# A change to a kernel

A Trainium2 kernel in raw Bass. Each change is traced through the code before it is run; then its result is given, and at the end why.

## The inputs

From the reference program:

~~~python
D_MODEL = 1024
BATCH = 1
SEQ = 256
DEPTH = 2
CHUNK = 64
Q_BLOCK = 128
N_A_LAYERS = DEPTH // 2
N_B_LAYERS = DEPTH - N_A_LAYERS
DIFF_HEAD_DIM = 64
DIFF_V_DIM = 2 * DIFF_HEAD_DIM
DIFF_HEADS = D_MODEL // DIFF_V_DIM
DIFF_WIDTH = DIFF_HEADS * DIFF_V_DIM
MLA_NOPE_DIM = 128
MLA_ROPE_DIM = 64
MLA_V_DIM = 128
MLA_HEADS = D_MODEL // MLA_V_DIM
MLA_Q_RANK = 384
MLA_KV_RANK = 256
ROPE_BASE = 10000.0
N_EXPERTS = 32
N_GROUPS = 8
TOP_K = 2
EXPERT_FF = 256
NORM_EPS = 1e-5
DEEPNORM_ALPHA = (2 * DEPTH) ** 0.25
DEEPNORM_BETA = (8 * DEPTH) ** -0.25
kernel_name = 'hybrid_diffattn_mla_moe_deepnorm'
_drawn_inputs = setup_inputs
def setup_inputs(seed: int = 0) -> dict:
    key = jax.random.key(seed)
    ks = jax.random.split(key, 19)
    d = D_MODEL
    def nrm(k, shape, scale):
        return jax.random.normal(k, shape, dtype=jnp.float32) * scale
    return {
        'x': nrm(ks[0], (BATCH, SEQ, d), 1.0),
        'diff_w_qkv': nrm(ks[1], (N_A_LAYERS, d, 3 * DIFF_WIDTH), d ** -0.5),
        'diff_lambda': nrm(ks[2], (N_A_LAYERS, 4, DIFF_HEAD_DIM), 0.1),
        'diff_subln_g': 1.0 + nrm(ks[3], (N_A_LAYERS, DIFF_V_DIM), 0.01),
        'diff_w_o': nrm(ks[4], (N_A_LAYERS, DIFF_WIDTH, d), DEEPNORM_BETA * DIFF_WIDTH ** -0.5),
        'mla_w_kv_a': nrm(ks[5], (d, MLA_KV_RANK + MLA_ROPE_DIM), d ** -0.5),
        'mla_kv_norm_g': 1.0 + nrm(ks[6], (MLA_KV_RANK,), 0.01),
        'mla_w_kv_b': nrm(ks[7], (MLA_KV_RANK, MLA_HEADS * (MLA_NOPE_DIM + MLA_V_DIM)), MLA_KV_RANK ** -0.5),
        'mla_w_q_a': nrm(ks[8], (N_B_LAYERS, d, MLA_Q_RANK), d ** -0.5),
        'mla_q_norm_g': 1.0 + nrm(ks[9], (N_B_LAYERS, MLA_Q_RANK), 0.01),
        'mla_w_q_b': nrm(ks[10], (N_B_LAYERS, MLA_Q_RANK, MLA_HEADS * (MLA_NOPE_DIM + MLA_ROPE_DIM)), MLA_Q_RANK ** -0.5),
        'mla_w_o': nrm(ks[11], (N_B_LAYERS, MLA_HEADS * MLA_V_DIM, d), DEEPNORM_BETA * (MLA_HEADS * MLA_V_DIM) ** -0.5),
        'router_w': nrm(ks[12], (d, N_EXPERTS), d ** -0.5),
        'router_b': nrm(ks[13], (N_EXPERTS,), 0.01),
        'moe_w_gate': nrm(ks[14], (DEPTH, N_EXPERTS, d, EXPERT_FF), d ** -0.5),
        'moe_w_up': nrm(ks[15], (DEPTH, N_EXPERTS, d, EXPERT_FF), d ** -0.5),
        'moe_w_down': nrm(ks[16], (DEPTH, N_EXPERTS, EXPERT_FF, d), DEEPNORM_BETA * EXPERT_FF ** -0.5),
        'ln_g': 1.0 + nrm(ks[17], (DEPTH, 2, d), 0.01),
        'ln_b': nrm(ks[18], (DEPTH, 2, d), 0.01),
    }
def setup_inputs(seed=0):
    import zlib
    import numpy as np
    out = dict(_drawn_inputs(seed))
    spreads = {}
    factors = {'diff_subln_g': 8.0, 'mla_kv_norm_g': 8.0, 'mla_q_norm_g': 8.0}
    for name, (base, spread) in spreads.items():
        noise = np.random.default_rng([zlib.crc32(name.encode()), seed]).standard_normal(out[name].shape)
        drawn = base * np.exp(spread * noise) if base else spread * noise
        out[name] = jnp.asarray(drawn.astype(out[name].dtype))
    for name, factor in factors.items():
        out[name] = (out[name] * factor).astype(out[name].dtype)
    return out
~~~

## The kernel

This version passes the check below. Parts that the changes do not touch are left out, as marked.

~~~python
import math
from contextlib import ExitStack
import numpy as np
import concourse.bass as bass
from concourse import mybir
F32 = mybir.dt.float32
F32R = mybir.dt.float32r
BF16 = mybir.dt.bfloat16
I32 = mybir.dt.int32
ALU = mybir.AluOpType
ACT = mybir.ActivationFunctionType
AX = mybir.AxisListType
P = 128
SEQ = 256
TT = SEQ // P
D = 1024
KD = D // P
# ... lines 18 to 20 left out
HEADS = 8
DH = 64
NOPE, ROPE, KVR, QR = 128, 64, 256, 384
LAMBDA_INIT = 0.8 - 0.6 * math.exp(-0.3 * 0)
MLA_SCALE = (NOPE + ROPE) ** -0.5
EXPERTS, GROUPS, FF = 32, 8, 256
# ... lines 27 to 29 left out
PAIRS = EXPERTS // 2
SLOTS = 3
# ... lines 32 to 34 left out
GU = KD * FF
DN = (FF // P) * D
SLOT = 4 * GU + 2 * DN
CONST = {}
# ... lines 39 to 43 left out
CONSTS = _at
# ... lines 45 to 55 left out
    seen = blocked(lambda q, k: (k // CHUNK) <= (q // CHUNK))
# ... lines 57 to 71 left out
        self.eng, self.sem, self.n = eng, sem, 0
# ... lines 73 to 83 left out
def build(nc, consts, x, diff_w_qkv, diff_lambda, diff_subln_g, diff_w_o, mla_w_kv_a, mla_kv_norm_g, mla_w_kv_b,
          mla_w_q_a, mla_q_norm_g, mla_w_q_b, mla_w_o, router_w, router_b, moe_w_gate, moe_w_up, moe_w_down,
          ln_g, ln_b, out):
    with ExitStack() as ctx:
        def sb(name, shape, dt=F32):
            return ctx.enter_context(nc.sbuf_tensor(name, shape, dt))
        def sb_and_rounded(name, shape):
            t = sb(name, shape)
            size = 4 * int(np.prod(shape[1:]))
# ... lines 93 to 99 stand in the diff
        scratch = sb("scratch", [P, 1920])
        cst = sb("cst", [P, CONSTS])
        tri_b = sb("tri_b", [P, P], BF16)
# ... lines 103 to 106 left out
        subg = sb("subln_g_sb", [P, 1])
# ... lines 108 to 119 left out
        ident, ones = (cst[:, slice(*CONST[n])] for n in ("ident", "ones"))
        dist, mask = (cst[:, slice(*CONST[n])] for n in ("dist", "mask"))
        cos, sin = (cst[:, slice(*CONST[n])].rearrange("p (t f) -> p t f", t=TT) for n in ("cos", "sin"))
        ecol, rowc = (cst[:, slice(*CONST[n])] for n in ("ecol", "rowc"))
# ... lines 124 to 147 stand in the diff
        c_q = work[:, 6144:6912].rearrange("p (t n) -> p t n", t=TT)
        c_kv = work[:, 6912:7424].rearrange("p (t n) -> p t n", t=TT)
# ... lines 150 to 157 left out
        rope_tmp = scratch[:, 1536:1792].rearrange("p (h d) -> p h d", h=HEADS)
        rope_tmp2 = sq_junk[:, 0:256].rearrange("p (h d) -> p h d", h=HEADS)
# ... lines 160 to 166 stand in the diff
        top = work[:, KD * XW + 2 * KD * P:KD * XW + 3 * KD * P]
        rw = work[:, 7680:7936].rearrange("p (k e) -> p k e", k=KD)
# ... lines 169 to 175 left out
        def xs_hi(t, k):
            part, first = (0, 0) if t == 0 else (1 + k // 4, 4 * (k // 4))
# ... lines 178 to 187 left out
        h_sb = scratch[:, 1024:1280]
# ... lines 189 to 204 stand in the diff
        ld_gb = [Phase(sems, {"gb": 32}, n) for n in range(4)]
        cast_ready, zeroed, lam_ready, lam_exp = (sem(n) for n in ("cast_ready", "zeroed", "lam_ready", "lam_exp"))
        totals = {"ps": 4, "sb": KD}
        sems = {n: sem("xt_" + n) for n in totals}
        xt = [Phase(sems, totals, n) for n in range(4)]
        qkv_ps, qkv_act, qkv_dve = sem("qkv_ps"), sem("qkv_act"), sem("qkv_dve")
        totals = {"sc_ps": 2 * HEADS, "sc_read": 2 * HEADS, "mx_ready": 2 * HEADS, "e_ready": 4 * HEADS,
                  "r_ready": HEADS, "e1_scaled": 2 * HEADS, "p_ready": 2 * HEADS, "pt_ps": HEADS, "pt_sb": HEADS,
                  "o_ps": HEADS, "o_sb": HEADS}
        sems = {n: sem(n) for n in totals}
# ... lines 215 to 220 stand in the diff
        ln = [Phase(sems, totals, n) for n in range(4)]
        mq = {n: sem("mla_" + n) for n in (
# ... lines 223 to 230 left out
        sems = {n: sem("moe_" + n) for n in totals}
        mo = [Phase(sems, totals, l) for l in range(2)]
        uses = [len(range(s, PAIRS, SLOTS)) for s in range(SLOTS)]
        sems = [{n: sem(f"ring_{n}{s}") for n in ("gu", "dn")} for s in range(SLOTS)]
        rings = [[Phase(sems[s], {"gu": 64 * uses[s], "dn": 32 * uses[s]}, l) for s in range(SLOTS)]
# ... lines 236 to 239 left out
        dve_chain, act_chain, pool_chain = sem("dve_chain"), sem("act_chain"), sem("pool_chain")
# ... lines 241 to 256 left out
        def routing():
            c, at_ = {}, 0
# ... lines 259 to 266 left out
        def rotate(eng, link, dst, src, t, tmp, heads):
# ... lines 268 to 275 left out
            link(eng.tensor_tensor(tmp, src[:, :, lo], s, ALU.mult))
            return eng.tensor_tensor(dst[:, :, hi], dst[:, :, hi], tmp, ALU.add)
# ... lines 278 to 290 stand in the diff
                        sp.dma_start(slot_gu(s, j)[:, u, :, :],
                                     w[l, i * 2 + j].rearrange("(p k) f -> p k f", k=KD)).then_inc(rings[l][s]["gu"], 16)
            def load_down(l, i, s):
                for j in range(2):
                    sp.dma_start(slot_dn(s, j), moe_w_down[l, i * 2 + j].rearrange("(k p) n -> p k n", p=P))\
                      .then_inc(rings[l][s]["dn"], 16)
            def load_pair(l, i, s):
                load_gate_up(l, i, s)
                load_down(l, i, s)
# ... lines 300 to 313 left out
            def overflow(l):
                with sp.If(overflows(sp, l)):
# ... lines 316 to 325 left out
                    overflow_steps(sp, step)
# ... lines 327 to 337 stand in the diff
            sp.dma_start(qa, mla_w_q_a[0].rearrange("(p k) n -> p k n", k=KD)).then_inc(ld_qa, 16)
            sp.dma_start(kva, mla_w_kv_a.rearrange("(p k) n -> p k n", k=KD)).then_inc(ld_kva, 16)
            sp.wait_ge(*mo[0]("y_ps", 14))
            load_ln(1)
# ... lines 342 to 359 stand in the diff
            sp.wait_ge(*mo[1]("xg_ready", 2 * PAIRS))
            load_ln(3)
            for t in range(TT):
                sp.wait_ge(*ln[3](("x_dve", "x_pool")[t], 1))
# ... lines 364 to 366 left out
        def _(pe):
            def mm(dst, lhsT, rhs, start, stop):
                return pe.matmul(dst, lhsT, rhs, start=start, stop=stop, skip_group_check=True)
            def transpose_x(n):
                for t in range(TT):
                    if n:
                        pe.wait_ge(*ln[n - 1]("norm", (1, 3)[t]))
                    for k in range(KD):
                        at_ = (k % 2) * SEQ + t * P
                        last = pe.transpose(psum[:, 4 + k // 2, at_:at_ + P], xs[:, t, k::KD], ident)
# ... lines 377 to 412 stand in the diff
                pe.wait_ge(qkv_act, 8)
                pe.wait_ge(qkv_dve, 8)
                pe.wait_ge(zeroed, 2)
                def scores(h):
                    if h >= 2:
                        pe.wait_ge(*s("sc_read", 2 * (h - 1)))
                    for c in range(2):
                        bank = psum[:, 2 * (h % 2) + c, :]
                        mm(bank[:, 0:P], qz[:, h, c, 0:P], kT[:, h, 0:P], True, True)
                        mm(bank[:, P:3 * P], qz[:, h, c, P:SEQ], kT[:, h, :], True, True).then_inc(s["sc_ps"], 1)
# ... lines 423 to 430 left out
                def values(h):
# ... lines 432 to 438 left out
                    mm(bank[:, P:SEQ], aT[:, 2 * P:3 * P], v[:, 1, hv], False, True).then_inc(s["o_ps"], 1)
# ... lines 440 to 446 left out
                for b in range(4):
                    pe.wait_ge((on_dve, on_pool)[b // 2], 1)
                    for h in (2 * b, 2 * b + 1):
                        for t in range(TT):
                            a = (h % 2) * SEQ + t * P
# ... lines 452 to 458 stand in the diff
                for t in range(TT):
# ... lines 460 to 490 left out
                for g in range(12):
# ... lines 492 to 497 left out
                    if g < 8:
                        w, src, n = (qb_h, cqT, QR // P) if g < 4 else (kvb_h, ckvT, KVR // P)
# ... lines 500 to 503 left out
                    else:
                        t, half = (g - 8) // 2, (g - 8) % 2
# ... lines 506 to 530 left out
                def scores(h):
# ... lines 532 to 537 left out
                    mm(bank[:, P:3 * P], qrz[:, h, P:SEQ], krT2, False, True).then_inc(s["sc_ps"], 1)
                def transposes(h):
# ... lines 540 to 542 left out
                    for b in range(3):
                        last = pe.transpose(psum[:, 2 + h % 2, b * P:(b + 1) * P], mlg[:, h % 2, b * P:(b + 1) * P],
                                            ident)
                    last.then_inc(s["pt_ps"], 1)
# ... lines 547 to 553 stand in the diff
                    mm(bank[:, P:SEQ], v[:, 1, hv], pT[:, SEQ:3 * P], False, True).then_inc(s["o_ps"], 1)
                scores(0)
                scores(1)
                for h in range(HEADS):
                    transposes(h)
# ... lines 559 to 566 stand in the diff
                pe.wait_ge(ld_rw[l], 16)
# ... lines 568 to 576 left out
                pe.wait_ge(cast_ready, 3)
# ... lines 578 to 688 left out
        def _(act):
            chain = Chain(act, act_chain)
# ... lines 691 to 704 stand in the diff
                    act.activation(ln_sd[:, t:t + 1], ln_mv[:, t, 1:2], ACT.Sqrt, bias=eps[:, :]).then_inc(ln[n]["sd"], 1)
                    cols = (slice(0, D), slice(0, D // 2))[t]
                    act.wait_ge(*ln[n]("rstd", t + 1))
# ... lines 708 to 730 stand in the diff
                nlr = small[:, 24:28].rearrange("p (b q) -> p b q", b=2)
                part = (slice(0, P), slice(P, 3 * P))
# ... lines 733 to 739 left out
                def scale_second(h):
                    act.wait_ge(*s("r_ready", h + 1))
                    for q in range(2):
                        e = lg[:, h % 2, 1, part[q]]
                        act.activation(e, e, ACT.Copy, scale=nlr[:, h % 2, q:q + 1]).then_inc(s["e1_scaled"], 1)
                def out(h):
                    act.wait_ge(*s("o_ps", h + 1))
                    act.copy(o_sb[:, h, :], psum[:, 6 + h % 2, 0:SEQ]).then_inc(s["o_sb"], 1)
                exps(0)
                for h in range(HEADS):
                    scale_second(h)
                    if h + 1 < HEADS:
                        exps(h + 1)
# ... lines 753 to 765 stand in the diff
                for i, (bank, n) in enumerate(((2, QR), (3, QR), (0, KVR), (1, KVR))):
# ... lines 767 to 771 left out
                act.activation(cqT[:, 0, :], psum[:, 4, 0:SEQ], ACT.Copy, scale=qg[:, 0:1]).then_inc(mq["ct_sb"], 1)
                act.activation(cqT[:, 1, :], psum[:, 4, SEQ:], ACT.Copy, scale=qg[:, 1:2]).then_inc(mq["ct_sb"], 1)
# ... lines 774 to 778 left out
                for g in range(0, 12, 2):
                    act.wait_ge(mq["b_ps"], g + 1)
                    src = psum[:, banks[g], :]
# ... lines 782 to 790 left out
                for b in range(2):
                    act.wait_ge(mq["qt_ps"], b + 1)
                    src = psum[0:ROPE, (7, 4)[b], :].rearrange("p (h t) -> p h t", h=2)
# ... lines 794 to 803 left out
                def out(h):
                    act.wait_ge(*s("o_ps", h + 1))
                    act.copy(oT[:, h, :], psum[:, 4 + h % 2, 0:SEQ]).then_inc(s["o_sb"], 1)
                exps(0)
                for h in range(HEADS):
# ... lines 809 to 811 left out
                    if h >= 1:
                        act.wait_ge(*s("o_ps", h))
# ... lines 814 to 819 stand in the diff
                act.wait_ge(*m("lg_ps", 1))
                act.activation(routing()["score"], psum[:, 1, 0:64], ACT.Sigmoid).then_inc(m["score"], 1)
                for part, (t, k0, k1) in zip(hi_parts, hi_of):
                    act.wait_ge(*ln[2 * l](("x_dve", "x_pool")[t], 1))
                    act.copy(part, xs_tiles(t, k0, k1)).then_inc(m["hi_ready"], 1)
                for k in range(0, KD, 2):
                    act.wait_ge(*m("sort_ps", k + 1))
                    act.copy(xsT[:, k, 0:NSLOT], psum[:, k, :]).then_inc(m["sort_act"], 1)
# ... lines 828 to 859 left out
            with nc.allow_non_contiguous_dma(reason="norm scales as columns, once"):
                act.dma_start(subg[:, :], diff_subln_g[0].rearrange("(p a) -> p a", a=1)).then_inc(ld_misc, 16)
                act.dma_start(qg[:, :], mla_q_norm_g[0].rearrange("(k p) -> p k", p=P)).then_inc(ld_misc, 16)
                act.dma_start(kvg[:, :], mla_kv_norm_g.rearrange("(k p) -> p k", p=P)).then_inc(ld_misc, 16)
                for col, w in ((gcol, ln_g), (bcol, ln_b)):
                    act.dma_start(col[:, :, :], w.rearrange("l j (p k) -> p (l j) k", k=KD)[:, 0:3, :])\
                       .then_inc(ld_misc, 16)
            diff_attention()
            layer_norm(0)
            act.wait_ge(ld_misc, 16 * MISC)
# ... lines 870 to 876 left out
        def _(dve):
            chain = Chain(dve, dve_chain)
# ... lines 879 to 892 stand in the diff
                    chain(dve.scalar_tensor_tensor(out=xs[:, t, :], in0=xs[:, t, :], scalar=ALPHA,
                                                   in1=psum[:, 2 * t:2 * t + 2, :].rearrange("p b n -> p (b n)"),
                                                   op0=ALU.mult, op1=ALU.add))
                def statistics(t):
                    for c in range(2):
                        chain(dve.bn_stats(ln_stats[:, t, c, :], xs[:, t, c * 512:(c + 1) * 512]))
                    dve.bn_aggr(ln_mv[:, t, :], ln_stats[:, t, :, :].rearrange("p c s -> p (c s)"))\
                       .then_inc(ln[n]["var"], 1)
                def scales(t):
                    dve.wait_ge(*ln[n]("sd", t + 1))
                    chain(dve.reciprocal(ln_rstd[:, t:t + 1], ln_sd[:, t:t + 1]))
                    dve.tensor_scalar(ln_nb[:, t:t + 1], ln_mv[:, t, 0:1], ln_rstd[:, t:t + 1], -1.0, ALU.mult,
                                      ALU.mult).then_inc(ln[n]["rstd"], 1)
# ... lines 906 to 911 left out
                dve.wait_ge(*ln[n]("rstd", 2))
                dve.tensor_scalar(xs[:, 1, D // 2:], xs[:, 1, D // 2:], ln_rstd[:, 1:2], ln_nb[:, 1:2], ALU.mult,
                                  ALU.add).then_inc(ln[n]["norm"], 1)
            def scale_shift(n):
                dve.wait_ge(*ln[n]("norm", 3))
                dve.wait_ge(*ld_gb[n]("gb", 32))
                chain(dve.tensor_tensor(xs[:, 0, :], xs[:, 0, :], gb[n][:, 0, :], ALU.mult))
                dve.tensor_tensor(xs[:, 0, :], xs[:, 0, :], gb[n][:, 1, :], ALU.add).then_inc(ln[n]["x_dve"], 1)
# ... lines 920 to 954 stand in the diff
                rec = small[:, 16:24].rearrange("p (b q c) -> p b q c", b=2, q=2)
# ... lines 956 to 995 left out
                dve.wait_ge(*s("o_sb", HEADS))
# ... lines 997 to 1003 left out
                dve.wait_ge(rs_ready, 1)
# ... lines 1005 to 1014 stand in the diff
                scale_shift(1)
                sd, rstd = small[:, 4:8], small[:, 8:12]
                for i, (bank, n) in enumerate(((2, QR), (3, QR), (0, KVR), (1, KVR))):
                    dve.wait_ge(mq["sd"], i + 1)
                    chain(dve.reciprocal(rstd[:, i:i + 1], sd[:, i:i + 1]))
                    dst = c_q[:, i, :] if i < 2 else c_kv[:, i - 2, :]
# ... lines 1021 to 1025 left out
                dve.tensor_scalar(cqT[:, 2, :], psum[:, 5, 0:SEQ], qg[:, 2:3], None, ALU.mult).then_inc(mq["ct_sb"], 1)
# ... lines 1027 to 1030 left out
                for t in range(TT):
                    dst = kr2[:, t, 0:ROPE].unsqueeze(1)
# ... lines 1033 to 1035 left out
                for g in range(1, 12, 2):
# ... lines 1037 to 1041 left out
                    src = psum[:, banks[g], :]
# ... lines 1043 to 1054 left out
                for b in range(2):
                    dve.wait_ge(mq["qt_ps"], b + 1)
                    src = psum[ROPE:P, (7, 4)[b], :].rearrange("p (h t) -> p h t", h=2)
# ... lines 1058 to 1072 left out
                def probabilities(h):
                    dve.wait_ge(*s("e_ready", 2 * (h + 1)))
                    chain(dve.reciprocal(rec[:, h % 2, :], sums[:, h % 2, :]))
# ... lines 1076 to 1087 stand in the diff
                dve.wait_ge(*xt[2 * l + 1]("ps", 4))
                scale_shift(2 * l)
                dve.wait_ge(*m("lgt_ps", 1))
                dve.tensor_copy(logit_T, psum[0:EXPERTS, 0, 0:SEQ]).then_inc(m["lgt_sb"], 1)
# ... lines 1092 to 1183 left out
                def weights(i, r, buf, part, ready, n):
                    at_ = ecol[:, bass.ds(i + r * PAIRS, 1)]
# ... lines 1186 to 1218 left out
            layer_norm(0, lambda t: dve.wait_ge(wo_ps[0], 2 * t + 2))
# ... lines 1220 to 1222 left out
            layer_norm(2, lambda t: dve.wait_ge(wo_ps[1], 2 * t + 2))
# ... lines 1224 to 1227 left out
        def _(pool):
            chain = Chain(pool, pool_chain)
            def layer_norm(n):
                pool.wait_ge(*ln[n]("norm", 3))
                if n < 3:
                    pool.wait_ge(*xt[n + 1]("ps", 4))
# ... lines 1234 to 1239 stand in the diff
                    last = pool.tensor_copy(xg[:, buf, :, j * WIN:(j + 1) * WIN], xsT[:, :, bass.ds(a, WIN)])
                    last.then_inc(ready, 1)
            def moe(l):
                m = mo[l]
                pool.wait_ge(*ln[2 * l]("x_dve", 1))
# ... lines 1245 to 1247 left out
                pool.wait_ge(*ln[2 * l]("x_pool", 1))
# ... lines 1249 to 1269 left out
                with pool.If(overflows(pool, l)):
# ... lines 1271 to 1274 left out
                    overflow_steps(pool, step)
# ... lines 1276 to 1281 stand in the diff
            rs = small[:, 32:48].rearrange("p (h q) -> p h q", h=HEADS)
            o4 = o_sb[:, 4:8, :].rearrange("p h (q d) -> p h q d", q=2)
# ... lines 1284 to 1288 left out
            pool.memset(qrz[ROPE:P, 0::2, :], 0.0).then_inc(mq["zeroed"], 1)
            pool.wait_ge(mq["zeroed"], 1)
            pool.memset(qrz[0:ROPE, 1::2, :], 0.0).then_inc(mq["zeroed"], 1)
            pool.wait_ge(mq["zeroed"], 2)
            layer_norm(1)
# ... lines 1294 to 1299 stand in the diff
INPUTS = ["x", "diff_w_qkv", "diff_lambda", "diff_subln_g", "diff_w_o", "mla_w_kv_a", "mla_kv_norm_g", "mla_w_kv_b",
          "mla_w_q_a", "mla_q_norm_g", "mla_w_q_b", "mla_w_o", "router_w", "router_b", "moe_w_gate", "moe_w_up",
# ... lines 1302 to 1315 left out
~~~

## The check

Each version is built for the chip and then run in the instruction-level simulator with its race detector on. The run must end, and the outputs must be finite and agree with the reference within bounds. A version can fail by a data race, a semaphore race, a deadlock, NaN or inf, wrong values, a read of memory that it has not written, or a refusal by the build. The simulator fills memory that was never written with NaN and refuses most reads of bytes that still belong to an earlier tile. The race detector takes semaphore waits and drains, with what follows from them, as order. Queue order serves between TensorE's matmuls and transposes, except in the row-tile case below; on another engine it does not order a compute instruction's write after an earlier compute instruction's read, whatever the distance. It also counts as data races, when nothing orders them, two engines on one PSUM bank and 32-partition quadrant, reads included; two matmuls from different row tiles of one tiling mode into one bank and quadrant; and two Pool instructions in which different Q7 cores both read or both write the same 16 partitions, the cores being counted from each operand's start partition. A wait on an engine's compute instruction covers its earlier compute instructions. Most reads of SBUF or PSUM bytes last written under another tensor's name are refused, padding included.

## Change 1, to the kernel above

~~~diff
--- before.py
+++ after.py
@@ -93,7 +93,7 @@
             return t, nc.alloc_sbuf_tensor_at(name + "_rounded", shape, F32R, offset=nc.sbuf_base - size)
         def sem(name):
             return ctx.enter_context(nc.semaphore(name))
-        ring = sb("ring", [P, SLOTS * SLOT])
+        ring, ring_r = zip(*(sb_and_rounded(f"ring{s}", [P, SLOT]) for s in range(SLOTS)))
         xs = sb("x_res", [P, TT, D])
         xT, xT_r = sb_and_rounded("x_T", [P, KD, SEQ])
         work, work_r = sb_and_rounded("work", [P, 8192])
@@ -124,24 +124,34 @@
         w8, w32, ekey = (cst[:, slice(*CONST[n])] for n in ("w8", "w32", "key"))
         tri_f = work[:, 8064:8192]
         psum = ctx.enter_context(nc.psum_tensor("psum", [P, 8, 512], F32))
-        wqkv = ring[:, 0:6 * 4096].rearrange("p (c k n) -> p c k n", c=6, k=KD)
-        wo_a = ring[:, 2 * SLOT:2 * SLOT + 8192].rearrange("p (h n) -> p h n", h=HEADS)
+        def qkv_chunk(r, c):
+            a = (c % 3) * 4096
+            return r[2 - c // 3][:, a:a + 4096].rearrange("p (k n) -> p k n", k=KD)
+        w_hi = ring_r[0][:, 0:8192].rearrange("p (b k n) -> p b k n", b=2, k=KD)
+        x_lo = ring_r[0][:, 8192:10240].rearrange("p (k t) -> p k t", k=KD)
+        wo_a, wo_b = 0, 4096
+        def wo(r, at_, h):
+            return r[2][:, at_ + h * D:at_ + (h + 1) * D]
+        def wo_hi(at_, h):
+            a = (8192 if h < 4 or at_ == wo_a else 0) + (h % 4) * D
+            return ring_r[1 + h // 4][:, a:a + D]
         qz = work[:, 0:4096].rearrange("p (h c t) -> p h c t", h=HEADS, c=2)
         kT = work[:, 4096:6144].rearrange("p (h t) -> p h t", h=HEADS)
         v = work[:, 6144:8192].rearrange("p (t n) -> p t n", t=TT)
         o_sb = qz[:, :, 0, :]
         o_sq = qz[:, :, 1, :]
-        oT = xT
+        oT = xT_r
+        o_lo_a = work_r[:, 0:4096].rearrange("p (h c t) -> p h c t", h=HEADS, c=2)[:, :, 1, :]
+        o_lo_b = work_r[:, 0:2048].rearrange("p (h t) -> p h t", h=HEADS)
         lg = scratch[:, 0:1536].rearrange("p (b c n) -> p b c n", b=2, c=2)
         aT = scratch[:, 1536:1920]
         lam_in = scratch[:, 0:256].rearrange("p (i d) -> p i d", i=4)
         lam_prod = scratch[:, 256:384].rearrange("p (i d) -> p i d", i=2)
         lam_dot = small[:, 28:30]
-        kva = ring[:, SLOT:SLOT + 2560].rearrange("p (k n) -> p k n", k=KD)
-        qa = ring[:, SLOT + 2560:SLOT + 5632].rearrange("p (k n) -> p k n", k=KD)
-        qb = ring[:, SLOT + 5632:SLOT + 10240].rearrange("p (k n) -> p k n", k=QR // P)
-        kvb = ring[:, 2 * SLOT:2 * SLOT + 4096].rearrange("p (k n) -> p k n", k=KVR // P)
-        wo_b = ring[:, 2 * SLOT + 4096:3 * SLOT].rearrange("p (h n) -> p h n", h=HEADS)
+        kva = ring[1][:, 0:2560].rearrange("p (k n) -> p k n", k=KD)
+        qa = ring[1][:, 2560:5632].rearrange("p (k n) -> p k n", k=KD)
+        qb = ring[1][:, 5632:10240].rearrange("p (k n) -> p k n", k=QR // P)
+        kvb = ring[2][:, 0:4096].rearrange("p (k n) -> p k n", k=KVR // P)
         qnT = work[:, 0:2048].rearrange("p (h t) -> p h t", h=HEADS)
         qrz = work[:, 2048:4096].rearrange("p (h t) -> p h t", h=HEADS)
         knT = kT
@@ -160,7 +170,7 @@
         mlg = scratch[:, 0:768].rearrange("p (b n) -> p b n", b=2)
         pT = scratch[:, 768:1152]
         gb = [a.rearrange("p (s n) -> p s n", s=2) for a in (
-            work[:, 4096:6144], ring[:, SLOT + 10240:2 * SLOT], work[:, 4096:6144], work[:, 0:2048])]
+            work[:, 4096:6144], ring[1][:, 10240:SLOT], work[:, 4096:6144], work[:, 0:2048])]
         XW = NSLOT + WIN
         xsT = work[:, 0:KD * XW].rearrange("p (k s) -> p k s", k=KD)
         xg = work[:, KD * XW:KD * XW + SLOTS * KD * P].rearrange("p (b k c) -> p b k c", b=SLOTS, k=KD)
@@ -189,16 +199,19 @@
         hT = scratch[:, 1280:1536].rearrange("p (k c) -> p k c", k=FF // P)
         g_tmp = scratch[:, 1536:1792]
         def slot_gu(s, j):
-            a = s * SLOT + j * 2 * GU
-            return ring[:, a:a + 2 * GU].rearrange("p (u k f) -> p u k f", u=2, k=KD)
+            a = j * 2 * GU
+            return ring[s][:, a:a + 2 * GU].rearrange("p (u k f) -> p u k f", u=2, k=KD)
         def slot_dn(s, j):
-            a = s * SLOT + 4 * GU + j * DN
-            return ring[:, a:a + DN].rearrange("p (k n) -> p k n", k=FF // P)
+            a = 4 * GU + j * DN
+            return ring[s][:, a:a + DN].rearrange("p (k n) -> p k n", k=FF // P)
         ld_x = [sem(f"ld_x{t}") for t in range(TT)]
         MISC = 7
-        ld_cst, ld_misc, ld_lam = sem("ld_cst"), sem("ld_misc"), sem("ld_lam")
+        ld_ident, ld_cst, ld_misc, ld_lam = sem("ld_ident"), sem("ld_cst"), sem("ld_misc"), sem("ld_lam")
+        x_hi_ready, w_hi_ready, w_lo_ready, w_pool_ready = (
+            sem(n) for n in ("x_hi_ready", "w_hi_ready", "w_lo_ready", "w_pool_ready"))
         ld_rw = [sem(f"ld_router{l}") for l in range(2)]
         ld_qkv = [sem(f"ld_qkv{c}") for c in range(6)]
+        ld_qkv0b = sem("ld_qkv0b")
         ld_wo_a = sem("ld_wo_a")
         ld_kva, ld_qa, ld_qb, ld_kvb, ld_wo_b = (sem(n) for n in ("ld_kva", "ld_qa", "ld_qb", "ld_kvb", "ld_wo_b"))
         sems = {"gb": sem("ld_ln")}
@@ -215,6 +228,7 @@
         at = [Phase(sems, totals, l) for l in range(2)]
         sq_ready, ss_ready, sd_ready, rs_ready = sem("sq_ready"), sem("ss_ready"), sem("sd_ready"), sem("rs_ready")
         on_dve, on_pool, ot_ps, ot_sb = sem("on_dve"), sem("on_pool"), sem("ot_ps"), sem("ot_sb")
+        o_lo_ready = sem("o_lo_ready")
         wo_ps = [sem(f"wo_ps{l}") for l in range(2)]
         totals = {"var": TT, "sd": TT, "rstd": TT, "norm": TT + 1, "x_dve": 1, "x_pool": 1}
         sems = {n: sem("ln_" + n) for n in totals}
@@ -278,13 +292,22 @@
         block = ctx.enter_context(nc.Block())
         @block.sync
         def _(sp):
-            sp.dma_start(cst[:, :], consts[:, 0:CONSTS]).then_inc(ld_cst, 16)
+            sp.dma_start(ident, consts[:, 0:P]).then_inc(ld_ident, 16)
             for t in range(TT):
                 sp.dma_start(xs[:, t, :], x[0, t * P:(t + 1) * P, :]).then_inc(ld_x[t], 16)
             wq = diff_w_qkv[0].rearrange("(p k) n -> p k n", k=KD)
-            for c in range(6):
-                sp.dma_start(wqkv[:, c, :, :], wq[:, :, c * 512:(c + 1) * 512]).then_inc(ld_qkv[c], 16)
-            sp.dma_start(wo_a, diff_w_o[0].rearrange("(h p) n -> p h n", p=P)).then_inc(ld_wo_a, 16)
+            for half, ld in enumerate((ld_qkv[0], ld_qkv0b)):
+                cols = slice(half * 256, (half + 1) * 256)
+                sp.dma_start(qkv_chunk(ring, 0)[:, :, cols], wq[:, :, cols]).then_inc(ld, 16)
+            for c in range(1, 6):
+                sp.dma_start(qkv_chunk(ring, c), wq[:, :, c * 512:(c + 1) * 512]).then_inc(ld_qkv[c], 16)
+                if c == 1:
+                    sp.dma_start(cst[:, P:], consts[:, P:CONSTS]).then_inc(ld_cst, 16)
+            def load_wo(w, at_, ld):
+                sp.dma_start(ring[2][:, at_:at_ + HEADS * D].rearrange("p (h n) -> p h n", h=HEADS),
+                             w[0].rearrange("(h p) n -> p h n", p=P)).then_inc(ld, 16)
+            sp.wait_ge(qkv_ps, 4)
+            load_wo(diff_w_o, wo_a, ld_wo_a)
             def load_gate_up(l, i, s):
                 for j in range(2):
                     for u, w in enumerate((moe_w_gate, moe_w_up)):
@@ -327,11 +350,12 @@
                     sp.wait_ge(ov[l]["y_ps"], PAIRS * (ROUNDS - 1))
             sp.wait_ge(qkv_ps, 12)
             load_pair(0, 0, 0)
-            load_pair(0, 1, 1)
+            load_gate_up(0, 1, 1)
             sp.wait_ge(*at[0]("sc_ps", 2 * HEADS))
             load_ln(0)
             load_router(0)
             sp.wait_ge(wo_ps[0], 4)
+            load_down(0, 1, 1)
             load_pair(0, 2, 2)
             moe(0)
             sp.wait_ge(*mo[0]("gu_ps", 14))
@@ -342,18 +366,19 @@
             sp.dma_start(qb, mla_w_q_b[0].rearrange("(k p) n -> p k n", p=P)).then_inc(ld_qb, 16)
             sp.wait_ge(*mo[0]("y_ps", 15))
             sp.dma_start(kvb, mla_w_kv_b.rearrange("(k p) n -> p k n", p=P)).then_inc(ld_kvb, 16)
-            sp.dma_start(wo_b, mla_w_o[0].rearrange("(h p) n -> p h n", p=P)).then_inc(ld_wo_b, 16)
+            load_wo(mla_w_o, wo_b, ld_wo_b)
             overflow(0)
             sp.wait_ge(*mo[0]("y_ps", PAIRS))
             load_pair(1, 0, 0)
             sp.wait_ge(mq["b_ps"], 4)
             sp.wait_ge(*ln[1]("x_dve", 1))
             sp.wait_ge(*ln[1]("x_pool", 1))
-            load_pair(1, 1, 1)
+            load_gate_up(1, 1, 1)
             sp.wait_ge(*at[1]("sc_ps", HEADS))
             load_ln(2)
             load_router(1)
             sp.wait_ge(wo_ps[1], 4)
+            load_down(1, 1, 1)
             load_pair(1, 2, 2)
             moe(1)
             overflow(1)
@@ -377,36 +402,49 @@
                         if t and k % 2:
                             last.then_inc(xt[n]["ps"], 1)
                 pe.wait_ge(*xt[n]("sb", KD))
-            def out_projection(l, w, ld):
-                pe.wait_ge(ld, 16)
-                for t in range(TT):
-                    for c in range(2):
-                        for h in range(HEADS):
-                            last = mm(psum[:, 2 * t + c, :], oT[:, h, t * P:(t + 1) * P],
-                                      w[:, h, c * 512:(c + 1) * 512], h == 0, h == HEADS - 1)
-                        last.then_inc(wo_ps[l], 1)
+            def products(dst, lhsT, rhs, first, last):
+                (a_hi, a_lo), (b_hi, b_lo) = lhsT, rhs
+                mm(dst, a_hi, b_hi, first, False)
+                mm(dst, a_hi, b_lo, False, False)
+                return mm(dst, a_lo, b_hi, False, last)
+            def out_projection(l, w, o_lo):
+                for t in range(TT):
+                    tok = slice(t * P, (t + 1) * P)
+                    for h in range(HEADS):
+                        if t == 0 and h < 4:
+                            pe.wait_ge(w_pool_ready, 4 * l + h + 1)
+                        if t == 0 and h >= 4:
+                            pe.wait_ge(w_lo_ready, 24 + 4 * l + h - 3)
+                        for c in range(2):
+                            cols = slice(c * 512, (c + 1) * 512)
+                            last = products(psum[:, 2 * t + c, :], (oT[:, h, tok], o_lo[:, h, tok]),
+                                            (wo_hi(w, h)[:, cols], wo(ring_r, w, h)[:, cols]), h == 0, h == HEADS - 1)
+                    last.then_inc(wo_ps[l], 2)
             def diff_attention():
-                pe.wait_ge(ld_cst, 16)
+                pe.wait_ge(ld_ident, 16)
                 for t in range(TT):
                     pe.wait_ge(ld_x[t], 16)
                 transpose_x(0)
                 g = 0
                 for c in range(4):
-                    pe.wait_ge(ld_qkv[c], 16)
                     for m in range(4):
+                        pe.wait_ge(w_lo_ready, 4 * c + m + 1)
+                        cols = slice(m * P, (m + 1) * P)
                         for k in range(KD):
-                            last = mm(psum[:, g % 8, (m % 2) * SEQ:(m % 2 + 1) * SEQ],
-                                      wqkv[:, c, k, m * P:(m + 1) * P], xT[:, k, :], k == 0, k == KD - 1)
+                            last = products(psum[:, g % 8, (m % 2) * SEQ:(m % 2 + 1) * SEQ],
+                                            (w_hi[:, c % 2, k, cols], qkv_chunk(ring_r, c)[:, k, cols]),
+                                            (xT_r[:, k, :], x_lo[:, k, :]), k == 0, k == KD - 1)
                         if m % 2:
                             last.then_inc(qkv_ps, 1)
                             g += 1
                 for c in range(4, 6):
-                    pe.wait_ge(ld_qkv[c], 16)
+                    pe.wait_ge(w_lo_ready, 4 * c + 4)
                     for t in range(TT):
                         pe.wait_ge((qkv_act, qkv_dve)[g % 2], 2 * ((g - 8) // 2 + 1))
+                        tok = slice(t * P, (t + 1) * P)
                         for k in range(KD):
-                            last = mm(psum[:, g % 8, :], xT[:, k, t * P:(t + 1) * P], wqkv[:, c, k, :],
-                                      k == 0, k == KD - 1)
+                            last = products(psum[:, g % 8, :], (xT_r[:, k, tok], x_lo[:, k, tok]),
+                                            (w_hi[:, c % 2, k, :], qkv_chunk(ring_r, c)[:, k, :]), k == 0, k == KD - 1)
                         last.then_inc(qkv_ps, 1)
                         g += 1
                 s = at[0]
@@ -452,7 +490,7 @@
                             last = pe.transpose(psum[:, 4 + b, a:a + P], o_sb[:, h, t * P:(t + 1) * P], ident)
                     last.then_inc(ot_ps, 1)
                 pe.wait_ge(ot_sb, 4)
-                out_projection(0, wo_a, ld_wo_a)
+                out_projection(0, wo_a, o_lo_a)
             def mla_attention():
                 transpose_x(2)
                 pe.wait_ge(ld_qa, 16)
@@ -547,7 +585,7 @@
                 def values(h):
                     pe.wait_ge(*s("pt_sb", h + 1))
                     if h >= 2:
-                        pe.wait_ge(*s("o_sb", h - 1))
+                        pe.wait_ge(o_lo_ready, h - 1)
                     bank = psum[:, 4 + h % 2, :]
                     hv = slice(h * P, (h + 1) * P)
                     mm(bank[:, 0:SEQ], v[:, 0, hv], pT[:, 0:SEQ], True, False)
@@ -559,8 +597,8 @@
                     if h + 2 < HEADS:
                         scores(h + 2)
                     values(h)
-                pe.wait_ge(*s("o_sb", HEADS))
-                out_projection(1, wo_b, ld_wo_b)
+                pe.wait_ge(o_lo_ready, HEADS)
+                out_projection(1, wo_b, o_lo_b)
             def moe(l):
                 m = mo[l]
                 transpose_x(2 * l + 1)
@@ -691,14 +729,14 @@
             def act_xt(n):
                 for b in (0, 2):
                     act.wait_ge(*xt[n]("ps", b + 1))
-                    if n == 0:
-                        act.copy(xT[:, 2 * b:2 * b + 2, :], psum[:, 4 + b, :].rearrange("p (k t) -> p k t", k=2))\
-                           .then_inc(xt[n]["sb"], 2)
-                        continue
                     for k in (2 * b, 2 * b + 1):
                         act.activation(xT[:, k, :], psum[:, 4 + b, (k % 2) * SEQ:(k % 2 + 1) * SEQ], ACT.Identity,
                                        scale=gcol[:, n - 1, k:k + 1], bias=bcol[:, n - 1, k:k + 1])\
                            .then_inc(xt[n]["sb"], 1)
+            def wo_upper(w, ld):
+                act.wait_ge(ld, 16)
+                for h in range(4, HEADS):
+                    act.copy(wo_hi(w, h), wo(ring, w, h)).then_inc(w_hi_ready, 1)
             def layer_norm(n):
                 for t in range(TT):
                     act.wait_ge(*ln[n]("var", t + 1))
@@ -708,23 +746,38 @@
                     act.activation(xs[:, t, cols], xs[:, t, cols], ACT.Identity, scale=ln_rstd[:, t:t + 1],
                                    bias=ln_nb[:, t:t + 1]).then_inc(ln[n]["norm"], 1)
             def diff_attention():
-                act_xt(0)
-                act.wait_ge(lam_ready, 2)
-                act.activation(lam_dot, lam_dot, ACT.Exp).then_inc(lam_exp, 1)
-                for g in (0, 2):
+                for b in range(4):
+                    act.wait_ge(*xt[0]("ps", b + 1))
+                    act.copy(xT_r[:, 2 * b:2 * b + 2, :], psum[:, 4 + b, :].rearrange("p (k t) -> p k t", k=2))\
+                       .then_inc(x_hi_ready, 1)
+                def move(g):
                     act.wait_ge(qkv_ps, g + 1)
-                    for c in range(2):
-                        rows = slice(c * DH, (c + 1) * DH)
-                        act.mul(qz[rows, 2 * g:2 * g + 2, c, :], psum[rows, g, :].rearrange("p (h t) -> p h t", h=2),
-                                DH ** -0.5).then_inc(qkv_act, 1)
-                for g in (4, 6):
-                    act.wait_ge(qkv_ps, g + 1)
-                    act.copy(kT[:, 2 * (g - 4):2 * (g - 4) + 2, :], psum[:, g, :].rearrange("p (h t) -> p h t", h=2))\
-                       .then_inc(qkv_act, 1)
-                for g in (8, 10):
-                    act.wait_ge(qkv_ps, g + 1)
-                    c = (g - 8) // 2
-                    act.copy(v[:, 0, c * 512:(c + 1) * 512], psum[:, g % 8, :]).then_inc(qkv_act, 1)
+                    src = psum[:, g % 8, :]
+                    if g < 4:
+                        for c in range(2):
+                            rows = slice(c * DH, (c + 1) * DH)
+                            act.mul(qz[rows, 2 * g:2 * g + 2, c, :], src[rows, :].rearrange("p (h t) -> p h t", h=2),
+                                    DH ** -0.5).then_inc(qkv_act, 1)
+                    elif g < 8:
+                        act.copy(kT[:, 2 * (g - 4):2 * (g - 4) + 2, :], src.rearrange("p (h t) -> p h t", h=2))\
+                           .then_inc(qkv_act, 1)
+                    else:
+                        c = (g - 8) // 2
+                        act.copy(v[:, 0, c * 512:(c + 1) * 512], src).then_inc(qkv_act, 1)
+                for c in range(6):
+                    for m in range(4):
+                        if m % 2 == 0 or c == 1:
+                            act.wait_ge(ld_qkv0b if c == 0 and m else ld_qkv[c], 16)
+                        if c >= 2:
+                            act.wait_ge(qkv_ps, 2 * (c - 2) + m // 2 + 1)
+                        cols = slice(m * P, (m + 1) * P)
+                        act.copy(w_hi[:, c % 2, :, cols], qkv_chunk(ring, c)[:, :, cols]).then_inc(w_hi_ready, 1)
+                    if c >= 1:
+                        move(2 * (c - 1))
+                    if c == 1:
+                        act.wait_ge(lam_ready, 2)
+                        act.activation(lam_dot, lam_dot, ACT.Exp).then_inc(lam_exp, 1)
+                move(10)
                 s = at[0]
                 nmx = small[:, 0:8].rearrange("p (b q c) -> p b q c", b=2, q=2)
                 sums = small[:, 8:16].rearrange("p (b q c) -> p b q c", b=2, q=2)
@@ -753,13 +806,14 @@
                     if h >= 1:
                         out(h - 1)
                 out(HEADS - 1)
+                wo_upper(wo_a, ld_wo_a)
                 ss, sd = small[:, 32:48], small[:, 48:64]
                 act.wait_ge(ss_ready, 1)
                 act.activation(sd, ss, ACT.Sqrt, scale=1.0 / P, bias=eps[:, :]).then_inc(sd_ready, 1)
-                for b in (0, 2):
+                for b in range(4):
                     act.wait_ge(ot_ps, b + 1)
                     act.activation(oT[:, 2 * b:2 * b + 2, :], psum[:, 4 + b, :].rearrange("p (h t) -> p h t", h=2),
-                                   ACT.Copy, scale=subg[:, :]).then_inc(ot_sb, 1)
+                                   ACT.Copy, scale=subg[:, :]).then_inc(x_hi_ready, 1)
             def mla_attention():
                 act_xt(2)
                 ss, sd = small[:, 0:4], small[:, 4:8]
@@ -814,6 +868,7 @@
                         out(h - 1)
                     act.copy(pT, psum[:, 2 + h % 2, 0:3 * P]).then_inc(s["pt_sb"], 1)
                 out(HEADS - 1)
+                wo_upper(wo_b, ld_wo_b)
             def moe(l):
                 m = mo[l]
                 act_xt(2 * l + 1)
@@ -879,14 +934,15 @@
             def dve_xt(n):
                 for b in (1, 3):
                     dve.wait_ge(*xt[n]("ps", b + 1))
-                    if n == 0:
-                        dve.tensor_copy(xT[:, 2 * b:2 * b + 2, :], psum[:, 4 + b, :].rearrange("p (k t) -> p k t", k=2))\
-                           .then_inc(xt[n]["sb"], 2)
-                        continue
                     for k in (2 * b, 2 * b + 1):
                         dve.tensor_scalar(xT[:, k, :], psum[:, 4 + b, (k % 2) * SEQ:(k % 2 + 1) * SEQ],
                                           gcol[:, n - 1, k:k + 1], bcol[:, n - 1, k:k + 1], ALU.mult, ALU.add)\
                            .then_inc(xt[n]["sb"], 1)
+            def wo_lower(l, w):
+                for h in range(4, HEADS):
+                    dve.wait_ge(w_hi_ready, 24 + 4 * l + h - 3)
+                    dve.tensor_tensor(wo(ring_r, w, h), wo(ring, w, h), wo_hi(w, h), ALU.subtract)\
+                       .then_inc(w_lo_ready, 1)
             def layer_norm(n, ready):
                 def add(t):
                     ready(t)
@@ -920,35 +976,50 @@
             def prepare():
                 dve.memset(zeros_b[:, :], 0.0).then_inc(cast_ready, 1)
                 dve.memset(eps[:, :], EPS).then_inc(lam_ready, 1)
+            def constants():
                 dve.wait_ge(ld_cst, 16)
                 dve.tensor_copy(ones_b[:, :], ones).then_inc(cast_ready, 1)
-            def diff_attention():
-                dve_xt(0)
                 dve.wait_ge(ld_misc, 16 * MISC)
                 dve.tensor_copy(tri_b[:, :], tri_f).then_inc(cast_ready, 1)
                 dve.wait_ge(ld_lam, 16)
                 chain(dve.tensor_tensor(lam_prod, lam_in[:, 0::2, :], lam_in[:, 1::2, :], ALU.mult))
                 dve.tensor_reduce(lam_dot, lam_prod, AX.X, ALU.add).then_inc(lam_ready, 1)
+            def diff_attention():
+                for b in range(4):
+                    dve.wait_ge(x_hi_ready, b + 1)
+                    dve.tensor_tensor(x_lo[:, 2 * b:2 * b + 2, :], psum[:, 4 + b, :].rearrange("p (k t) -> p k t", k=2),
+                                      xT_r[:, 2 * b:2 * b + 2, :], ALU.subtract).then_inc(xt[0]["sb"], 2)
+                def move(g):
+                    dve.wait_ge(qkv_ps, g + 1)
+                    src = psum[:, g % 8, :]
+                    if g < 4:
+                        for c in range(2):
+                            rows = slice(c * DH, (c + 1) * DH)
+                            dve.tensor_scalar(qz[rows, 2 * g:2 * g + 2, c, :],
+                                              src[rows, :].rearrange("p (h t) -> p h t", h=2), DH ** -0.5, None,
+                                              ALU.mult).then_inc(qkv_dve, 1)
+                    elif g < 8:
+                        dve.tensor_copy(kT[:, 2 * (g - 4):2 * (g - 4) + 2, :],
+                                        src.rearrange("p (h t) -> p h t", h=2)).then_inc(qkv_dve, 1)
+                    else:
+                        dve.wait_ge(cast_ready, 3)
+                        c = (g - 8) // 2
+                        dve.tensor_copy(v[:, 1, c * 512:(c + 1) * 512], src).then_inc(qkv_dve, 1)
+                for c in range(6):
+                    for m in range(4):
+                        dve.wait_ge(w_hi_ready, 4 * c + m + 1)
+                        cols = slice(m * P, (m + 1) * P)
+                        dve.tensor_tensor(qkv_chunk(ring_r, c)[:, :, cols], qkv_chunk(ring, c)[:, :, cols],
+                                          w_hi[:, c % 2, :, cols], ALU.subtract).then_inc(w_lo_ready, 1)
+                    if c == 0:
+                        constants()
+                    else:
+                        move(2 * (c - 1) + 1)
+                move(11)
                 dve.wait_ge(lam_exp, 1)
                 chain(dve.tensor_tensor(nlam[:, :], lam_dot[:, 1:2], lam_dot[:, 0:1], ALU.subtract))
                 chain(dve.tensor_scalar(nlam[:, :], nlam[:, :], LAMBDA_INIT, None, ALU.subtract))
                 chain(dve.tensor_scalar(subg[:, :], subg[:, :], 1.0 - LAMBDA_INIT, None, ALU.mult))
-                for g in (1, 3):
-                    dve.wait_ge(qkv_ps, g + 1)
-                    for c in range(2):
-                        rows = slice(c * DH, (c + 1) * DH)
-                        dve.tensor_scalar(qz[rows, 2 * g:2 * g + 2, c, :],
-                                          psum[rows, g, :].rearrange("p (h t) -> p h t", h=2), DH ** -0.5, None,
-                                          ALU.mult).then_inc(qkv_dve, 1)
-                for g in (5, 7):
-                    dve.wait_ge(qkv_ps, g + 1)
-                    dve.tensor_copy(kT[:, 2 * (g - 4):2 * (g - 4) + 2, :],
-                                    psum[:, g, :].rearrange("p (h t) -> p h t", h=2)).then_inc(qkv_dve, 1)
-                dve.wait_ge(cast_ready, 3)
-                for g in (9, 11):
-                    dve.wait_ge(qkv_ps, g + 1)
-                    c = (g - 8) // 2
-                    dve.tensor_copy(v[:, 1, c * 512:(c + 1) * 512], psum[:, g % 8, :]).then_inc(qkv_dve, 1)
                 s = at[0]
                 nmx = small[:, 0:8].rearrange("p (b q c) -> p b q c", b=2, q=2)
                 sums = small[:, 8:16].rearrange("p (b q c) -> p b q c", b=2, q=2)
@@ -1005,10 +1076,13 @@
                 o4 = o_sb[:, 0:4, :].rearrange("p h (q d) -> p h q d", q=2)
                 dve.tensor_tensor(o4, o4, rs[:, 0:4, :].unsqueeze(3).broadcast_to([P, 4, 2, P]), ALU.mult)\
                    .then_inc(on_dve, 1)
-                for b in (1, 3):
-                    dve.wait_ge(ot_ps, b + 1)
-                    dve.tensor_scalar(oT[:, 2 * b:2 * b + 2, :], psum[:, 4 + b, :].rearrange("p (h t) -> p h t", h=2),
-                                      subg[:, :], None, ALU.mult).then_inc(ot_sb, 1)
+                for b in range(4):
+                    dve.wait_ge(x_hi_ready, 4 + b + 1)
+                    dve.scalar_tensor_tensor(out=o_lo_a[:, 2 * b:2 * b + 2, :], in0=psum[:, 4 + b, :]
+                                             .rearrange("p (h t) -> p h t", h=2), scalar=subg[:, :],
+                                             in1=oT[:, 2 * b:2 * b + 2, :], op0=ALU.mult, op1=ALU.subtract)\
+                       .then_inc(ot_sb, 1)
+                wo_lower(0, wo_a)
             def mla_attention():
                 dve_xt(2)
                 dve.wait_ge(*xt[2]("ps", 4))
@@ -1076,12 +1150,20 @@
                     for q, part in enumerate((slice(0, P), slice(P, 3 * P))):
                         dve.tensor_scalar(mlg[:, h % 2, part], mlg[:, h % 2, part], rec[:, h % 2, q:q + 1], None,
                                           ALU.mult).then_inc(s["p_ready"], 1)
+                def o_lower(h):
+                    dve.wait_ge(*s("o_sb", h + 1))
+                    dve.tensor_tensor(o_lo_b[:, h, :], psum[:, 4 + h % 2, 0:SEQ], oT[:, h, :], ALU.subtract)\
+                       .then_inc(o_lo_ready, 1)
                 dve.wait_ge(mq["b_ps"], 12)
                 logits(0)
                 for h in range(HEADS):
                     if h + 1 < HEADS:
                         logits(h + 1)
                     probabilities(h)
+                    if h >= 1:
+                        o_lower(h - 1)
+                o_lower(HEADS - 1)
+                wo_lower(1, wo_b)
             def moe(l):
                 m = mo[l]
                 dve_xt(2 * l + 1)
@@ -1234,6 +1316,12 @@
                 pool.wait_ge(*ld_gb[n]("gb", 32))
                 chain(pool.tensor_tensor(xs[:, 1, :], xs[:, 1, :], gb[n][:, 0, :], ALU.mult))
                 pool.tensor_tensor(xs[:, 1, :], xs[:, 1, :], gb[n][:, 1, :], ALU.add).then_inc(ln[n]["x_pool"], 1)
+            def split_wo(l, w, ld):
+                pool.wait_ge(ld, 16)
+                for h in range(4):
+                    chain(pool.tensor_copy(wo_hi(w, h), wo(ring, w, h)))
+                    pool.tensor_tensor(wo(ring_r, w, h), wo(ring, w, h), wo_hi(w, h), ALU.subtract)\
+                        .then_inc(w_pool_ready, 1)
             def windows(i, r, buf, ready):
                 for j in range(2):
                     a = pool.value_load(offs[0:1, bass.ds(r * EXPERTS + i * 2 + j, 1)], min_val=0, max_val=NSLOT)
@@ -1276,6 +1364,8 @@
                     pool.wait_ge(ov[l]["xg"], 2 * PAIRS * (ROUNDS - 1))
             pool.memset(qz[DH:P, :, 0, :], 0.0).then_inc(zeroed, 1)
             pool.memset(qz[0:DH, :, 1, :], 0.0).then_inc(zeroed, 1)
+            pool.wait_ge(qkv_ps, 12)
+            split_wo(0, wo_a, ld_wo_a)
             pool.wait_ge(*at[0]("o_sb", HEADS))
             pool.tensor_tensor(o_sq[:, 4:8, :], o_sb[:, 4:8, :], o_sb[:, 4:8, :], ALU.mult).then_inc(sq_ready, 1)
             pool.wait_ge(rs_ready, 1)
@@ -1294,6 +1384,9 @@
             pool.wait_ge(mq["qr_raw"], 2)
             rotate(pool, chain, qr_rot[:, 1, :, :], qr_raw[:, 1, :, :], 1, rope_tmp2, HEADS)\
                 .then_inc(mq["qr_rot_pool"], 1)
+            pool.wait_ge(mq["b_ps"], 4)
+            pool.wait_ge(*ln[1]("x_dve", 1))
+            split_wo(1, wo_b, ld_wo_b)
             layer_norm(2)
             moe(1)
             layer_norm(3)
~~~

### Trace

1. The hunks.
- `ring` becomes three tensors, each with an F32R alias `ring_r[s]`.
- New views: `qkv_chunk`, `w_hi`, `x_lo`, `wo`, `wo_hi`, `o_lo_a`, `o_lo_b`; `oT = xT_r`.
- `kva`, `qa`, `qb`, `kvb`, `gb[1]`, `slot_gu`, `slot_dn` index `ring[s]`.
- New semaphores: `ld_ident`, `x_hi_ready`, `w_hi_ready`, `w_lo_ready`, `w_pool_ready`, `ld_qkv0b`, `o_lo_ready`.
- SP: split loads, `load_wo` behind `qkv_ps >= 4`, `load_down(l, 1, 1)` behind `wo_ps[l] >= 4`.
- PE: `products` (three matmuls), new waits in QKV, `out_projection`, MLA `values`.
- ACT: high parts of x, weights and o; `wo_upper`.
- DVE: low parts, `constants`, `o_lower`, `wo_lower`.
- Pool: `split_wo` twice.

2. Layout. GU = DN = 2048, SLOT = 12288, so the space is unchanged. Chunks 0-2 lie in `ring[2]`, 3-5 in `ring[1]`. `w_hi` is `ring_r[0][0:8192]`, `x_lo` 8192:10240. Layer 0: `wo` is `ring[2][0:8192]`; `wo_hi` is `ring_r[1][8192:12288]` for h<4, `ring_r[2][8192:12288]` for h≥4. Layer 1: `wo` is `ring[2][4096:12288]`; `wo_hi` for h≥4 is `ring_r[2][0:4096]`, over `kvb`. All in bounds.

3. Aliases. Is a read through `ring_r` refused as another tensor's bytes? `wo_hi`, `w_hi`, `x_lo` are written and read under the rounded name. Each `qkv_chunk(ring_r, c)` is written by DVE under that name before PE reads it, and later DMAs rewrite under `ring`. `o_lo_a` is written through `work_r` over `o_sq`, which is not read again in the printed lines. Later `qnT` writers, and the `xsT` writers other than ACT's, are left out. How the builder treats F32R outputs: the Trainium skill does not say.

4. x split. ACT copies bank 4+b after `xt[0]("ps", b + 1)` and bumps `x_hi_ready`; DVE reads the same bank after `x_hi_ready >= b + 1`, so the two readers are in order. PE bumps "ps" at t=1, k odd, its last write to that bank. DVE adds 2 four times: `xt[0]["sb"]` = 8 = KD. The wait on DVE implies the ACT copies.

5. Weight split counts. `w_hi_ready`: 24, then `wo_upper` 25-28 (layer 0), 29-32 (layer 1). DVE waits `24 + 4*l + h - 3`: h=4, l=0 gives 25; h=7, l=1 gives 32. `w_lo_ready` follows alike, and PE's waits match. Each has one producing engine.

6. Reuse of `w_hi[:, c % 2]`. ACT at c=2, m=0 waits `qkv_ps >= 1`: group 0 holds c=0, m=0,1, and PE waited `w_lo_ready` for it, so DVE's read is also done. c=4, m=3: `qkv_ps >= 6`, group 5 is c=2, m=2,3. c=5, m=3: `>= 8`, group 7. The load waits: c=0, m=0 `ld_qkv[0]` covers columns 0:256; m=2 `ld_qkv0b`. The in-place low write follows ACT's read by `w_hi_ready`.

7. Cycles in QKV. ACT `move(0)` after c=1 needs `qkv_ps >= 1`, from DVE c=0. DVE `constants()` waits `ld_cst`, issued by SP before its `qkv_ps >= 4` wait, and `ld_misc`, issued by ACT before `diff_attention()`. ACT then waits `lam_ready >= 2`, from `constants()`, which needs nothing later from ACT. PE g=8 waits `w_lo_ready >= 20` and `qkv_act >= 2` (bank 0 moved); g=9 `qkv_dve >= 2`; g=10, 11 wait 24 and 4 (banks 2, 3). Totals: 2+2+1+1+1+1 = 8 on each. Banks 4-7 at g=4..7 follow `xt` "sb". No cycle forms.

8. `load_wo` layer 0 writes chunks 0, 1 after `qkv_ps >= 4`, which is group 3, the end of c=1; covered. `load_pair(0, 0, 0)` and `load_gate_up(0, 1, 1)` follow `qkv_ps >= 12`. Pool writes `ring_r[1][8192:]` (chunk 5) after `qkv_ps >= 12`; the gate/up load stops at 8192. `load_down(0, 1, 1)` follows `wo_ps[0] >= 4`; the count is 2+2 = 4. ACT's `wo_upper` over chunk 2 follows `move(10)`, `qkv_ps >= 11`.

9. Pool `split_wo`. The copy is chained; the subtract is not, but the next copy touches head h+1 bytes only, all 128 partitions from 0, each core on its own 16. Its layer 1 target `ring_r[1][8192:12288]` overlaps `qb` (5632:10240) and `gb[1]` (10240:12288). `b_ps >= 4` covers the printed `qb_h` groups g<4; `x_dve` covers DVE's read of `gb[1]`. Does anything order Pool's own read of `gb[1]` in `layer_norm(1)`? Queue order does not order a write after a read. The last read bumps `x_pool`, on which Pool does not wait here. The following `rotate` uses `chain` as `link`, and a wait on a later Pool instruction covers earlier ones. The body of `Chain` is left out; if it waits on the linked instruction, the order holds. Readers of `qb` beyond g<4 are left out.

10. `wo_upper(wo_b)` over `kvb`. ACT reaches it after `out(7)`, waiting `o_ps`, a PE instruction later than all b groups. DVE `wo_lower` follows it by `w_hi_ready`.

11. Layer 0 output. ACT reads `subg`, scaled by DVE earlier; `ss_ready` (increment left out) and `on_dve` via `ot_ps` order it. Transposes fill bank 4+b fully before `ot_ps`; ACT then DVE read in order through `x_hi_ready` 5-8. `o_lo_a` head h occupies h*512+256.., apart from `o_sb` which PE still reads for later b. The earlier `o_sq` accesses precede `rs_ready`, which DVE waits on; Pool's square precedes it through `sq_ready`, as far as the names show. `ot_sb` = 4 from DVE alone. ACT's write to `xT_r` follows PE's QKV reads by `ot_ps`.

12. MLA. `o_lower(h)` reads bank 4+h%2 after ACT's copy (`o_sb`), and `values(h)` waits `o_lo_ready >= h - 1`, i.e. `o_lower(h-2)`, freeing the bank. h=2: `o_lower(0)` runs after `probabilities(1)`, needing `out(0)`, which ACT issues in trip 1 after `o_ps >= 1`. ACT `exps(1)` comes earlier. No cycle. Does `o_lo_b[:, h]` overwrite `qnT[:, h]` too early? `scores(h)` precedes `values(h)` on PE, and `o_sb` follows `o_ps`, so that head is read. `oT` aliases `xT`: `xt[2]` wrote under `xT`, `out(h)` rewrites each head under `xT_r` before PE reads it, and `act_xt`/`dve_xt` rewrite every k afterwards.

13. Accumulation. `products` starts only at k==0 or h==0. In QKV, the m odd group's start clears the bank bits after the m even group is complete; data stays. In `out_projection` c=0, 1 use banks 2t, 2t+1, one group each. In layer 1 these are banks 0-3, read last before `o_lo_ready >= 8` through the attention chain. The dropped lo×lo term is small against the three kept.

14. Removed waits. PE's `ld_cst` wait becomes `ld_ident`; `transpose_x` uses only `ident`. DVE waits `ld_cst` before attention, so `dist` and `mask` are covered for DVE and for what follows it. PE's `ld_wo` waits are implied by Pool and ACT. Both operands of each matmul in `products` are F32R; DVE ops take one PSUM input.

15. Weighing. No count, cycle or bank conflict fails. The riskiest new access is Pool's write of `wo_hi` over `gb[1]` and `qb`, closed by `b_ps >= 4`, `x_dve` and the chained `rotate` before it. Remaining risk: that race, or a builder check on F32R. The forecast is a pass.

Verdict before the run: it passes the check (chance of passing: 70 in 100).

### Result

The version failed with a data race.

~~~text
RaceCondition: Serialization hazard (Pool instruction with Q7 core 0 writing SBUF partitions 64-79 then Pool instruction with Q7 core 4 writing SBUF partitions 64-79): the earlier instruction is Pool instruction #5 and engine Pool is only synchronized with Pool instructions through #4 when the current instruction issues; two Q7 cores both reading, or both writing, the same 16 SBUF partitions at the same time can corrupt data and hang the Pool engine (seen on trn2 hardware). Make the Pool engine wait for the earlier instruction's completion before it issues the current one.
Earlier instruction:
I-4058 :  PL Memset out=[dt.float32@work_set+524288:[[8192, 64], [512, 8], [1, 256]]] mode=Const constant=0  update:S[zeroed]++1
Current instruction:
I-4062 :  PL TensorCopy wait:S[ld_wo_a]>=16 out=[dt.float32r@ring1_rounded_50_set+8192:[[12288, 128], [1, 1024]]] in=[dt.float32@ring2_set:[[12288, 128], [1, 1024]]]  update:S[pool_chain]++1
~~~

## Trying a fix

Pool instruction #5, `I-4058`, is `pool.memset(qz[DH:P, :, 0, :], 0.0)`: its offset 524288 is 64 * 8192, so it starts at partition 64. Cores are counted from there, so core 0 writes partitions 64-79. `I-4062`, the first copy of `split_wo(0, ...)`, starts at partition 0, so its core 4 writes 64-79. Between them Pool waits for `qkv_ps >= 12` and `ld_wo_a`, and neither implies the memset: PE waits for `zeroed` only after QKV. The added `split_wo(0, wo_a, ld_wo_a)` thus put full-width work ahead of the `o_sb` wait, which had covered both memsets. Step 9 counted cores only within `split_wo`. A repair can make Pool wait for the memsets; `zeroed >= 2` directly after them suffices. The layer 1 memsets are already followed by such a wait.

~~~diff
--- before.py
+++ after.py
@@ -1365,4 +1365,5 @@
             pool.memset(qz[DH:P, :, 0, :], 0.0).then_inc(zeroed, 1)
             pool.memset(qz[0:DH, :, 1, :], 0.0).then_inc(zeroed, 1)
+            pool.wait_ge(zeroed, 2)
             pool.wait_ge(qkv_ps, 12)
             split_wo(0, wo_a, ld_wo_a)
~~~

Both memsets raise `zeroed` to 2 and depend on nothing later, so the new wait cannot block and orders both before `split_wo`. No count changes, and PE's own wait for 2 stays true. The copy and subtract cover all 128 partitions from 0, so their cores agree. The remaining risk is a fault hidden behind this one: the layer 1 target over `qb` and `gb[1]`, a rounded-name read, or left-out code. These look closed, so a pass is likelier. Chance of passing: 80 in 100.

The patched version passed the check.

The run confirms that the wait on `zeroed` removes the hazard and that the check finds no other fault behind it; the patched version was not run on a chip. The patch cures the fault: Pool now waits for both memsets to complete. It undoes no line of change 1. The wait would serve equally well directly before `split_wo(0, wo_a, ld_wo_a)`.

## Why change 1 failed

The check's rule decides the case: two Pool instructions in which different cores write the same 16 partitions need a wait, even on different tensors. Before change 1 the next printed Pool instruction stood behind `at[0]("o_sb", HEADS)`, which follows PE's `pe.wait_ge(zeroed, 2)`.

The message reports corruption and hangs on trn2. The Trainium skill, "GPSIMD Engine Reference", says consecutive Pool instructions are no barrier between cores. No chip run is shown.

The trace in hindsight. Step 9 checked the Pool cores only inside `split_wo`: "all 128 partitions from 0, each core on its own 16". Step 8 tested the layer 0 write only against chunk 5's readers ("after `qkv_ps >= 12`") and SP's loads. No step set the first copy beside its predecessors on Pool, the two memsets printed directly above the new calls.

The bytes are disjoint, so a search for shared bytes could not find the fault; the start partitions had to be compared.

Step 15's riskiest access, the layer 1 write over `gb[1]` and `qb`, stands unchanged in the patched version and is not refused there. Step 15's remaining risks left out the Pool cores, so its forecast of a pass was false.

To carry over. When a Pool instruction is inserted, compare the start partitions of its operands with those of each earlier Pool instruction not yet waited on, and do the same for the Pool instructions that follow it. If different cores both read or both write the same 16 partitions, trace a wait to the earlier one's completion, even when the tensors differ.
